# A change to a kernel

A Trainium2 kernel in raw Bass. Each change is traced through the code before it is run; then its result is given, and at the end why.

## The inputs

From the reference program:

~~~python
D_MODEL = 2048
BATCH = 1
SEQ = 256
DEPTH = 1
CHUNK = 64
D_MIX = D_MODEL
D_A = D_MIX // 2
D_B = D_MIX // 4
D_C = D_MIX - D_A - D_B
CONV_A = 3
GMLP_BLOCK = 128
HEADS_B = 4
HEAD_DIM_B = D_B // HEADS_B
CONV_C = 31
D_IN = 3 * D_A + 2 * D_B + 2 * D_C
N_EXPERTS = 32
N_GROUPS = 8
EXPERTS_PER_GROUP = N_EXPERTS // N_GROUPS
TOP_K = 2
D_EXPERT = D_MODEL // 4
MOE_BLOCK = 256
LN_EPS = 1e-5
DEEPNORM_ALPHA = (2 * DEPTH) ** 0.25
DEEPNORM_BETA = (8 * DEPTH) ** -0.25
kernel_name = "hybrid_conv_gmlp_conformer_grouped_moe_deepnorm"
_drawn_inputs = setup_inputs
def setup_inputs(seed: int = 0) -> dict:
    key = jax.random.key(seed)
    ks = jax.random.split(key, 24)
    L, D, E, F = DEPTH, D_MODEL, N_EXPERTS, D_EXPERT
    nrm = lambda k, shape, scale: jax.random.normal(k, shape, jnp.float32) * scale
    return {
        "x": nrm(ks[0], (BATCH, SEQ, D), 1.0),
        "ln_in_g": 1.0 + nrm(ks[1], (D,), 0.02),
        "ln_in_b": nrm(ks[2], (D,), 0.02),
        "w_in": nrm(ks[3], (L, D, D_IN), D ** -0.5),
        "conv_a": nrm(ks[4], (L, CONV_A, D_A), CONV_A ** -0.5),
        "gate_ws": nrm(ks[5], (L, HEADS_B, GMLP_BLOCK, GMLP_BLOCK), GMLP_BLOCK ** -0.5),
        "gate_bs": 1.0 + nrm(ks[6], (L, HEADS_B, GMLP_BLOCK), 0.1),
        "ln_v_g": 1.0 + nrm(ks[7], (L, D_B), 0.02),
        "ln_v_b": nrm(ks[8], (L, D_B), 0.02),
        "conv_c": nrm(ks[9], (L, CONV_C, D_C), CONV_C ** -0.5),
        "conv_c_b": nrm(ks[10], (L, D_C), 0.02),
        "ln_c_g": 1.0 + nrm(ks[11], (L, D_C), 0.02),
        "ln_c_b": nrm(ks[12], (L, D_C), 0.02),
        "w_out": nrm(ks[13], (L, D_MIX, D), DEEPNORM_BETA * D_MIX ** -0.5),
        "ln1_g": 1.0 + nrm(ks[14], (L, D), 0.02),
        "ln1_b": nrm(ks[15], (L, D), 0.02),
        "w_router": nrm(ks[16], (D, E), D ** -0.5),
        "b_router": nrm(ks[17], (E,), 0.01),
        "w1": nrm(ks[18], (L, E, D, F), D ** -0.5),
        "w3": nrm(ks[19], (L, E, D, F), D ** -0.5),
        "w2": nrm(ks[20], (L, E, F, D), DEEPNORM_BETA * F ** -0.5),
        "ln2_g": 1.0 + nrm(ks[21], (L, D), 0.02),
        "ln2_b": nrm(ks[22], (L, D), 0.02),
    }
def setup_inputs(seed=0):
    import zlib
    import numpy as np
    out = dict(_drawn_inputs(seed))
    spreads = {}
    factors = {'ln_v_g': 8.0,
     'ln_v_b': 14.447,
     'conv_c_b': 3.38,
     'ln_c_g': 13.762,
     'ln_c_b': 8.0,
     'ln2_g': 7.641,
     'ln2_b': 7.818}
    for name, (base, spread) in spreads.items():
        noise = np.random.default_rng([zlib.crc32(name.encode()), seed]).standard_normal(out[name].shape)
        drawn = base * np.exp(spread * noise) if base else spread * noise
        out[name] = __import__('jax').numpy.asarray(drawn.astype(out[name].dtype))
    for name, factor in factors.items():
        out[name] = (out[name] * factor).astype(out[name].dtype)
    return out
~~~

## The kernel

This version passes the check below. Parts that the changes do not touch are left out, as marked.

~~~python
from contextlib import ExitStack
import concourse.bass as bass
from concourse import mybir
P = 128
F32 = mybir.dt.float32
F32R = mybir.dt.float32r
I32 = mybir.dt.int32
ALU = mybir.AluOpType
ACT = mybir.ActivationFunctionType
AX_X = mybir.AxisListType.X
EPS = 1e-5
ALPHA = 2.0 ** 0.25
FAR = 1e30
def hybrid_layer(nc, x, ln_in_g, ln_in_b, w_in, conv_a, gate_ws, gate_bs, ln_v_g, ln_v_b,
                 conv_c, conv_c_b, ln_c_g, ln_c_b, w_out, ln1_g, ln1_b, w_router, b_router,
                 w1, w3, w2, ln2_g, ln2_b, out):
    _, SEQ, D = x.shape
    TT = SEQ // P
    KT = D // P
    TAPS_A, D_A = conv_a.shape[1:]
    TAPS_C, D_C = conv_c.shape[1:]
# ... lines 22 to 24 left out
    E = w_router.shape[1]
    FE = w1.shape[3]
    FT = FE // P
    CW = 512
    CT = CW // P
    NG, GE = 8, 4
    CAP = 64
    BLOCKS = SEQ // CAP
    PAIRS = E // 2
    NC = D // CW
    N_IN = w_in.shape[2] // CW
    N_OUT = NC
    N_MIX = N_IN + N_OUT
    STEP_UNITS = 12
    SLOTS = 8
# ... lines 40 to 47 left out
    UNITS = KT // UNIT
    U_LEN = UNIT * CW
    UNIT_FLOATS = 2 * U_LEN
# ... lines 51 to 63 left out
    with ExitStack() as ctx:
        def sb(name, shape, dt=F32):
            return ctx.enter_context(nc.sbuf_tensor(name, shape, dt))
        def sem(name):
            return ctx.enter_context(nc.semaphore(name))
# ... lines 69 to 72 left out
        slot0 = sb("slot0", [P, UNIT_FLOATS])
        area_a = sb("area_a", [P, TT, D])
        area_b = sb("area_b", [P, TT, D])
# ... lines 76 to 80 left out
        psum = ctx.enter_context(nc.psum_tensor("psum", [P, 8, CW], F32))
# ... lines 82 to 104 left out
        at = 0
# ... lines 106 to 117 left out
        ident = sb("ident", [P, P])
        ones = sb("ones", [P, P])
        mean_w = sb("mean_w", [P, P])
        before = sb("before", [P, P])
        slot_no = sb("slot_no", [P, 2 * TT, CAP])
        group_key = sb("group_key", [P, TT, NG])
        table_scratch = sb("table_scratch", [P, 2])
        fold = sb("fold", [P, E])
        b_rt = sb("b_rt", [P, E])
        stats = sb("stats", [P, TT, NC, 6])
        mv = sb("mv", [P, TT, 2])
        rstd = sb("rstd", [P, TT, 4])
        v_stats = sb("v_stats", [P, TT, 6])
        c_rstd = sb("c_rstd", [P, 2, SEQ])
        rank = sb("rank", [P, TT, (BLOCKS + 1) * E])
        gate = sb("gate", [P, TT, (BLOCKS + 1) * E])
        one_hot = sb("one_hot", [P, 2, TT, 2 * CAP])
        one_hot_t = sb("one_hot_t", [P, TT, P], F32R)
        slot_gate = sb("slot_gate", [P, 1])
        overflow = sb("overflow", [P, 1], I32)
        flat_d = area_d[:].rearrange("p k s -> p (k s)")
        y_sb = flat_d[:, 0:NC * CW].rearrange("p (b d) -> p b d", b=NC)
        y_high, y_low = (nc.alloc_sbuf_tensor_at(f"y_{name}", [P, 2, CW], F32R, offset=d_at + 4 * 2 * CW * i)
                         for i, name in enumerate(("high", "low")))
# ... lines 142 to 148 stand in the diff
        w_sums, logit_rows = (one_hot[:, 1, t, 0:2 * E].rearrange("p (r e) -> p r e", r=2) for t in range(2))
        logit_bias = one_hot[:, 0].rearrange("p t s -> p (t s)")[:, 0:TT * E]
        slots = [slot0[:], flat_g, ring[:, SLOTS - 3, :]] + [ring[:, i, :] for i in range(SLOTS - 3)]
        rows_1 = router_w[0:2 * NC, 0:CW]
        logit_part = c_rstd[:, 0, :]
        gathered = area_c[:].rearrange("p k s -> p (k s)")[:, 0:KT * P].rearrange("p (k s) -> p k s", k=KT)
        s_rt, s_g2, s_gain = sem("router_weights_loaded"), sem("ln2_rows_loaded"), sem("gain_loaded")
        s_x = [sem(f"x_loaded{t}") for t in range(TT)]
        s_small, s_ws, s_g, s_vrow, s_out = (
            sem(n) for n in ("rows_loaded", "ws_loaded", "ln_rows_loaded", "v_rows_loaded", "stored"))
        raw_loaded = [sem(f"raw_unit_loaded{i}") for i in range(UNITS)]
        s_ln, ln_turned, ln_chan_ready = sem("ln_rows_loaded_small"), sem("ln_rows_turned"), sem("ln_chan_ready")
# ... lines 161 to 167 stand in the diff
        units_done = sem("units_done")
        experts_done = sem("expert_units_done")
        drained = [sem(f"psum_drained{i}") for i in range(3)]
        extra_ready, extra_drained = sem("extra_ready"), sem("extra_drained")
        dve_step = sem("dve_step")
        var_ready, root_ready = sem("var_ready"), sem("root_ready")
        scale_ready, normed, stats_done = sem("norm_scale_ready"), sem("normed"), sem("stats_done")
# ... lines 175 to 179 left out
        x1_ready, rows_scaled = sem("scaled_x1_ready"), sem("ln1_rows_scaled")
# ... lines 181 to 189 left out
        slot_gates_ready, slot_gates_kept = sem("slot_gates_ready"), sem("slot_gates_kept")
        y_high_ready, gates_done = sem("y_high_ready"), sem("token_gates_ready")
        gather_ready, gather_drained = sem("gather_ready"), sem("gather_drained")
        silu_ready, hidden_ready = sem("silu_ready"), sem("hidden_ready")
        ht_ready, ht_drained = sem("hidden_t_ready"), sem("hidden_t_drained")
# ... lines 195 to 201 stand in the diff
        def channel_psum(n):
            return chunk_psum(n).rearrange("p b (c s) -> p (b c) s", s=SEQ)
        def spread(row):
            return row.partition_broadcast(P)
        def group_of(g, t):
            half, r = divmod(g, 2)
            rows_of = area_a[:, t, half * D // 2:(half + 1) * D // 2].rearrange("p (s k) -> p k s", s=P)
            return (area_b[:, t, g * CW:(g + 1) * CW].rearrange("p (k s) -> p k s", k=UNIT),
                    rows_of[:, r * UNIT:(r + 1) * UNIT])
        block = ctx.enter_context(nc.Block())
        @block.sync
        def _(sp):
            for t in range(TT):
                sp.dma_start(area_a[:, t, :], x[0, t * P:(t + 1) * P, :]).then_inc(s_x[t], 16)
                if t == 0:
                    for r, src in enumerate((ln_in_g, ln_in_b)):
                        sp.dma_start(ln_rows[r * KT:(r + 1) * KT, :],
                                     src.rearrange("(k p) -> k p", p=P)).then_inc(s_ln, 16)
            for u in range(N_UNITS):
                n, q = divmod(u, UNITS)
                if n < N_IN:
                    src = w_in[0][:, in_cols[n]:in_cols[n] + CW]
                else:
                    src = w_out[0][:, (n - N_IN) * CW:(n - N_IN + 1) * CW]
                if u >= UNITS:
                    sp.wait_ge(units_done, u - UNITS + 1)
                sp.dma_start(raw_unit(u), src.rearrange("(q k p) c -> q p k c", q=UNITS, p=P)[q]).then_inc(
                    raw_loaded[q], 16)
                if u == UNITS - 1:
                    sp.dma_start(area_g[:, 0, :], spread(ln_in_g)).then_inc(s_g, 16)
                    sp.dma_start(area_g[:, 1, :], spread(ln_in_b)).then_inc(s_g, 16)
            sp.wait_ge(units_done, UNITS * (N_IN + 1))
            for r, src in enumerate((ln1_g[0], ln1_b[0])):
                sp.dma_start(gain[:, r, :].rearrange("p (h k) -> p h k", h=2),
                             src.rearrange("(h p k) -> p h k", h=2, p=P)).then_inc(s_gain, 16)
            sp.wait_ge(w_sums_ready, 1)
            for r, src in enumerate((ln1_g[0], ln1_b[0])):
                sp.dma_start(rows_1[r * NC:(r + 1) * NC, :], src.rearrange("(c w) -> c w", w=CW)).then_inc(s_rows, 16)
            def load_expert_unit(m, j, pair):
                sp.dma_start(slots[m % SLOTS], half_matrix(j, pair)).then_inc(loaded[m % SLOTS], 16)
            def half_matrix(j, pair):
                part, i = divmod(j, 2)
                return (w1, w3, w2)[part // 2][0, 2 * pair + i].rearrange("(h p r) d -> h p (r d)", h=2, p=P)[part % 2]
            def unit_used(it, j):
                if j < STEP_UNITS - 2:
                    sp.wait_ge(experts_done, (STEP_UNITS - 1) * it + j // 2 * 2 + 2)
                else:
                    sp.wait_ge(y_ready, NC * it + NC)
            load_expert_unit(0, 0, 0)
            sp.wait_ge(y_b_done, 1)
            sp.wait_ge(yc_done, CT)
            load_expert_unit(1, 1, 0)
            load_expert_unit(2, 2, 0)
            sp.wait_ge(units_done, N_UNITS - 2)
            load_expert_unit(3, 3, 0)
            sp.wait_ge(units_done, N_UNITS)
# ... lines 258 to 275 stand in the diff
                with sp.Fori(1, BLOCKS) as b:
                    with sp.Fori(0, PAIRS // TWO) as i2:
                        for n in range(TWO * STEP_UNITS):
# ... lines 279 to 300 stand in the diff
            nc.gpsimd.memset(mean_w[:], 1.0 / D_C).then_inc(consts, 1)
            pool.wait_ge(consts, 1)
            nc.gpsimd.affine_select(out=ident[:], in_=ones[:], compare_op=ALU.is_equal, fill=0.0, base=0,
                                    pattern=[[-1, P]], channel_multiplier=1).then_inc(consts, 1)
            nc.gpsimd.affine_select(out=before[:], in_=ones[:], compare_op=ALU.is_gt, fill=0.0, base=0,
                                    pattern=[[1, P]], channel_multiplier=-1).then_inc(consts, 1)
            nc.gpsimd.iota(slot_no[:], pattern=[[0, 2 * TT], [1, CAP]], base=1, channel_multiplier=0,
# ... lines 308 to 314 left out
            def input_low(k):
                pool.wait_ge(in_high, TT * k + 1)
                tiles = slice(4 * k, 4 * k + 4)
                nc.gpsimd.tensor_tensor(in_part[1][:, tiles, 0:P], area_d[:, tiles, 0:P],
                                        in_part[0][:, tiles, 0:P].bitcast(F32), ALU.subtract).then_inc(in_low_pool, 1)
            input_low(0)
            for k in range(1, GROUPS):
# ... lines 322 to 333 stand in the diff
            pe.wait_ge(consts, CONSTS)
            def turn_rows(ready, t):
                for g in range(KT // 4):
                    if g % 2 == 0:
                        pe.wait_ge(ready, 2 * t + g // 2 + 1)
                    for j in range(4):
                        k = 4 * g + j
                        mm = pe.transpose(psum[:, 4 * t + g, j * P:(j + 1) * P],
                                          area_b[:, t, k * P:(k + 1) * P], ident[:])
                    mm.then_inc(extra_ready, 1)
            pe.wait_ge(s_ln, 16 * 2)
            pe.transpose(psum[:, 7, 0:2 * KT], ln_rows, ident[0:2 * KT, 0:2 * KT]).then_inc(ln_turned, 1)
            turn_rows(normed, 0)
            pe.wait_ge(ln_chan_ready, 1)
            turn_rows(normed, 1)
# ... lines 349 to 403 left out
            pe.transpose(psum[:, 6, CT * ROWS:CT * ROWS + 2 * KT], ln_rows,
                         ident[0:2 * KT, 0:2 * KT]).then_inc(extra_ready, 1)
# ... lines 406 to 439 left out
            def turn_sums(c):
# ... lines 441 to 446 left out
                for t in range(TT):
# ... lines 448 to 453 left out
                    for j in range(CT):
                        at = c * CW + j * P
# ... lines 456 to 478 left out
            def spread_rows(c):
# ... lines 480 to 483 left out
                elif c >= 2:
                    pe.wait_ge(x1_ready, c - 1)
                for r in range(2):
                    one_row = ident[0:2 * NC, r * NC + c:r * NC + c + 1].to_broadcast([2 * NC, P])
# ... lines 488 to 508 left out
            def arrived(i2, s, j):
                fills = TWO * STEP_UNITS // SLOTS
                pair = [STEP_UNITS * s + j // 2 * 2 + i for i in range(2)]
                if j % 2 == 0:
                    for n in pair:
                        pe.wait_ge(loaded[n % SLOTS], 16 * fills * i2 + 16 * (n // SLOTS + 1))
                return [slots[n % SLOTS] for n in pair]
            def combine(it, c):
                if c == 0:
                    pe.wait_ge(gt_drained, it + 1)
                    pe.wait_ge(y_drained, NC * it + 2)
                else:
                    pe.wait_ge(y_drained, NC * it + c + 1)
                    pe.wait_ge(comb_added, NC * it + c)
                for t in range(TT):
                    pe.matmul(psum[:, 4 + t, :], one_hot_t[:, t, :], y_high[:, c % 2, :], start=True, stop=False)
                    mm = pe.matmul(psum[:, 4 + t, :], one_hot_t[:, t, :], y_low[:, c % 2, :], start=False, stop=True)
                mm.then_inc(comb_ready, 1)
            def combine_last(c):
                it = PAIRS - 1
                if c == 0:
                    pe.wait_ge(gt_drained, it + 1)
                pe.wait_ge(y_drained, NC * it + c + 1)
# ... lines 532 to 540 stand in the diff
                for t in range(TT):
                    mm = pe.matmul(psum[:, 3, 0:2], one_hot[:, b, t, :], gate[:, t, bass.ds(2 * it, 2)],
                                   start=t == 0, stop=t == TT - 1)
                mm.then_inc(slot_gates_ready, 1)
            def step(i2, s, behind, ahead, first=False, last=False):
                it = TWO * i2 + s
                for j in range(2 * UNITS):
                    if j < UNITS:
                        pe.wait_ge(gather_drained, 4 * it + j + 1)
                    w = [half.rearrange("p (k f) -> p k f", f=CW) for half in arrived(i2, s, j)]
                    for k in range(UNIT):
                        kk = UNIT * (j % UNITS) + k
                        r = kk % (2 * UNIT)
                        for i in range(2):
                            mm = pe.matmul(psum[i * CAP:(i + 1) * CAP, j // UNITS, :],
                                           gathered[:, kk, i * CAP:(i + 1) * CAP], w[i][:, r, :],
                                           start=kk == 0, stop=kk == KT - 1)
                    mm.then_inc(experts_done, 1)
                    if j == 1:
# ... lines 560 to 562 left out
                        if first:
# ... lines 564 to 569 left out
                    if first and 3 <= j < 3 + NC:
# ... lines 571 to 576 left out
                for f in range(FT):
                    mm = pe.transpose(psum[:, 0, f * P:(f + 1) * P], hidden[:, f * P:(f + 1) * P], ident[:])
                mm.then_inc(ht_ready, 1)
                for t in range(TT):
                    mm = pe.transpose(psum[:, 1, t * P:(t + 1) * P], one_hot[:, s, t, :], ident[:])
                mm.then_inc(gt_ready, 1)
                pe.wait_ge(ht_drained, it + 1)
                if behind:
# ... lines 585 to 594 stand in the diff
                                           hidden_t[:, f, i * CAP:(i + 1) * CAP], w[i][:, f % 2, c, :],
                                           start=f == 0, stop=f == FT - 1)
                        if f == FT - 1:
                            mm.then_inc(y_ready, 1)
                    if f < FT - 1:
                        mm.then_inc(experts_done, 1)
            pe.wait_ge(onehot_ready, 1)
            for g in range(2):
                pe.wait_ge(normed, 2 * TT + TT * (g + 1))
# ... lines 604 to 611 stand in the diff
                pe.wait_ge(onehot_ready, PAIRS + 1)
                pe.wait_ge(ht_drained, PAIRS)
                pe.wait_ge(gt_drained, PAIRS)
                pe.wait_ge(comb_added, NC * PAIRS)
                gather(PAIRS, 0, 0)
                gather(PAIRS, 0, 1)
                with pe.Fori(PAIRS // TWO, BLOCKS * PAIRS // TWO) as i2:
                    for s in range(TWO):
                        pe.wait_ge(comb_added, NC * (TWO * i2 + s))
                        pe.wait_ge(gt_drained, TWO * i2 + s)
# ... lines 622 to 630 stand in the diff
            for r, src in enumerate((conv_c_b, ln_c_g, ln_c_b)):
                act.dma_start(rows[TAPS_C + r:TAPS_C + r + 1, :], src).then_inc(s_small, 16)
            for h in range(2):
                act.dma_start(rows[ROW_A + h * TAPS_A:ROW_A + (h + 1) * TAPS_A, :],
                              conv_a[0][:, h * CW:(h + 1) * CW]).then_inc(s_small, 16)
            act.dma_start(ws_raw[:], gate_ws[0].rearrange("h i j -> i h j")).then_inc(s_ws, 16)
            act.dma_start(b_rt[:], spread(b_router)).then_inc(s_vrow, 16)
            act.dma_start(w_rt, w_router.rearrange("(k p) e -> p k e", p=P)).then_inc(s_rt, 16)
            def root(n, t):
                act.wait_ge(var_ready, n)
                act.activation(rstd[:, t, 1], rstd[:, t, 0], ACT.Sqrt).then_inc(root_ready, 1)
            def normalise_tile(t):
                act.wait_ge(scale_ready, t + 1)
                for h in range(2):
                    cols = slice(h * D // 2, (h + 1) * D // 2)
                    act.activation(area_b[:, t, cols], area_a[:, t, cols], ACT.Identity,
                                   scale=rstd[:, t, 2:3], bias=rstd[:, t, 3:4]).then_inc(normed, 1)
            def normalise_group(g):
                for t in range(TT):
                    dst, src = group_of(g, t)
                    act.activation(dst, src, ACT.Identity,
                                   scale=rstd[:, t, 2:3], bias=rstd[:, t, 3:4]).then_inc(normed, 1)
# ... lines 653 to 659 left out
            def input_plain(g):
                t, k = divmod(4 * g, KT)
                act.wait_ge(extra_ready, g + 1)
                for j in range(4):
                    ins = act.activation(area_d[:, k + j, t * P:(t + 1) * P], psum[:, g, j * P:(j + 1) * P],
                                         ACT.Identity, scale=ln_chan[:, 0, k + j:k + j + 1],
                                         bias=ln_chan[:, 1, k + j:k + j + 1])
                ins.then_inc(h_cm_ready[1], 1)
            def input_high(g):
# ... lines 669 to 671 left out
                at = slice(k, k + 4), slice(t * P, (t + 1) * P)
                act.activation(in_part[0][:, at[0], at[1]], area_d[:, at[0], at[1]], ACT.Copy).then_inc(in_high, 1)
# ... lines 674 to 678 left out
            for r, src in enumerate((ln1_g[0], ln1_b[0])):
                act.dma_start(ln_rows[r * KT:(r + 1) * KT, :],
                              src.rearrange("(k p) -> k p", p=P)).then_inc(s_ln, 16)
# ... lines 682 to 691 left out
            def load_rows():
                act.wait_ge(h0_ready, 2 * TT)
                act.dma_start(v_rows[:, 0, :], spread(ln_v_g[0])).then_inc(s_vrow, 16)
                act.dma_start(v_rows[:, 1, :], spread(ln_v_b[0])).then_inc(s_vrow, 16)
                act.dma_start(gate_shift, spread(gate_bs[0])).then_inc(s_vrow, 16)
# ... lines 697 to 721 left out
            def silu_c():
                act.wait_ge(c_norm, 1)
                for c in range(CT):
                    act.activation(area_d[:, 12 + c, :], yc[:, c, :], ACT.Silu,
                                   scale=chan[:, c, TAPS_C + 1:TAPS_C + 2],
                                   bias=chan[:, c, TAPS_C + 2:TAPS_C + 3]).then_inc(yc_done, 1)
# ... lines 728 to 782 left out
            act.wait_ge(scale_ready, TT * 2)
            for g in range(UNITS // 2):
                normalise_group(g)
            def keep_gathered(it, groups):
                for g in groups:
                    act.wait_ge(gather_ready, 4 * it + g + 1)
                    for k in range(4 * g, 4 * g + 4):
                        ins = act.activation(gathered[:, k, :], psum[:, 2 + g % 2, k % 4 * P:(k % 4 + 1) * P],
                                             ACT.Identity, scale=gain[:, 0, k:k + 1], bias=gain[:, 1, k:k + 1])
                    ins.then_inc(gather_drained, 1)
            def keep_y_high(it, c):
                act.wait_ge(y_ready, NC * it + c + 1)
                if c >= 2:
                    act.wait_ge(comb_ready, NC * it + c - 1)
                act.activation(y_high[:, c % 2, :], psum[:, 4 + c, :], ACT.Copy).then_inc(y_high_ready, 1)
            def keep_y_last(c):
                act.wait_ge(y_ready, NC * (PAIRS - 1) + c + 1)
                act.activation(y_sb[:, c, :], psum[:, 4 + c, :], ACT.Copy).then_inc(y_drained, 1)
            def keep_slot_gates(it):
                act.wait_ge(slot_gates_ready, it + 1)
                act.activation(slot_gate[0:CAP], psum[0:CAP, 3, 0:1], ACT.Copy)
                act.activation(slot_gate[CAP:P], psum[CAP:P, 3, 1:2], ACT.Copy).then_inc(slot_gates_kept, 1)
            def step(it, behind, ahead):
# ... lines 806 to 813 left out
                act.wait_ge(experts_done, (STEP_UNITS - 1) * it + UNITS)
# ... lines 815 to 818 left out
                act.activation(hidden_t, psum[:, 0, :].rearrange("p (f s) -> p f s", f=FT),
                               ACT.Copy).then_inc(ht_drained, 1)
                act.wait_ge(gt_ready, it + 1)
                act.activation(one_hot_t[:], psum[:, 1, 0:TT * P].rearrange("p (t s) -> p t s", t=TT),
# ... lines 823 to 827 left out
            for it in range(PAIRS):
                step(it, it > 0, it < PAIRS - 1)
# ... lines 830 to 833 left out
            with act.If(more > 0):
                keep_gathered(PAIRS, (0, 1))
                with act.Fori(PAIRS, BLOCKS * PAIRS) as it:
                    step(it, False, True)
                    for c in range(NC):
                        keep_y_high(it, c)
                act.nop()
# ... lines 841 to 849 stand in the diff
            steps = [0]
            def link(ins):
                steps[0] += 1
                ins.then_inc(dve_step, 1)
                dve.wait_ge(dve_step, steps[0])
            def variance(t):
                v.tensor_scalar(rstd[:, t, 0], mv[:, t, 1], EPS, None, ALU.add).then_inc(var_ready, 1)
            def inverse_root(n, t):
                dve.wait_ge(root_ready, n)
                link(v.reciprocal(rstd[:, t, 2], rstd[:, t, 1]))
            def norm_scale(n, one):
                inverse_root(n, one)
                v.scalar_tensor_tensor(out=rstd[:, one, 3], in0=mv[:, one, 0], scalar=-1.0, in1=rstd[:, one, 2],
                                       op0=ALU.mult, op1=ALU.mult).then_inc(scale_ready, one.stop - one.start)
            def scale_shift(t, h):
                dve.wait_ge(s_g, 32)
                cols = slice(h * D // 2, (h + 1) * D // 2)
                dst = area_b[:, t, cols]
                dve.wait_ge(normed, 2 * t + h + 1)
                link(v.tensor_tensor(dst, dst, area_g[:, 0, cols], ALU.mult))
                v.tensor_tensor(dst, dst, area_g[:, 1, cols], ALU.add).then_inc(h0_ready, 1)
            for t in range(TT):
                dve.wait_ge(s_x[t], 16)
                for c in range(NC):
                    link(v.bn_stats(stats[:, t, c, :], area_a[:, t, c * CW:(c + 1) * CW]))
# ... lines 875 to 880 left out
            def input_low(q):
                tiles = slice(4 * q, 4 * q + 4)
                dve.wait_ge(in_high, TT * (q + 1))
                v.tensor_tensor(in_part[1][:, tiles, P:SEQ], area_d[:, tiles, P:SEQ],
                                in_part[0][:, tiles, P:SEQ].bitcast(F32), ALU.subtract).then_inc(in_low, 1)
            def input_plain(g):
                t, k = divmod(4 * g, KT)
                dve.wait_ge(extra_ready, g + 1)
                for j in range(4):
                    ins = v.tensor_scalar(area_d[:, k + j, t * P:(t + 1) * P],
                                          psum[:, g, j * P:(j + 1) * P], ln_chan[:, 0, k + j:k + j + 1],
                                          ln_chan[:, 1, k + j:k + j + 1], ALU.mult, ALU.add)
                ins.then_inc(h_cm_ready[0], 1)
            def low(u):
                dve.wait_ge(high_ready, u + 1)
                v.tensor_tensor(w_low[u % UNITS][:], raw_unit(u), w_high[u % SPLITS][:].bitcast(F32),
                                ALU.subtract).then_inc(low_ready, 1)
# ... lines 898 to 915 left out
            def conv_c_taps(first, end):
                for k in range(first, end):
                    for c in range(CT):
# ... lines 919 to 921 left out
                        src = glu[:, c, k:k + SEQ]
                        if k == 0:
                            ins = v.tensor_scalar(yc[:, c, :], src, tap, chan[:, c, TAPS_C:TAPS_C + 1],
                                                  ALU.mult, ALU.add)
                        else:
                            ins = v.scalar_tensor_tensor(out=yc[:, c, :], in0=src, scalar=tap, in1=yc[:, c, :],
                                                         op0=ALU.mult, op1=ALU.add)
                        ins.then_inc(conv_c_step, 1)
# ... lines 930 to 936 left out
            def v_normalise():
# ... lines 938 to 940 left out
                v.tensor_scalar(v_tm[:, 1, :], v_ps[:, 1, :], mv[:, 1, 0:1], rstd[:, 1, 2:3],
                                ALU.subtract, ALU.mult).then_inc(drained[2], 1)
# ... lines 943 to 945 left out
                v.tensor_tensor(v_tm, v_tm, v_rows[:, 1:2, :].to_broadcast([P, TT, CW]),
                                ALU.add).then_inc(vn_ready, 1)
            def gate_b():
# ... lines 949 to 951 left out
                v.tensor_tensor(work[:, :, P:SEQ], z[:, :, P:SEQ], gate_shift, ALU.add).then_inc(z_used, 1)
                dve.wait_ge(z_used, 1)
                dve.wait_ge(drained[0], 2)
                v.tensor_tensor(area_d[:, 8:12, :], work, u_cm, ALU.mult).then_inc(y_b_done, 1)
            def norm_c_difference():
# ... lines 957 to 959 left out
                v.tensor_tensor(sigm, yc, yc, ALU.mult).then_inc(c_sq, 1)
            def norm_c():
                dve.wait_ge(c_var, 1)
                v.tensor_scalar(c_rstd[:, 0, :], psum[:, 7, 0:SEQ], EPS, None, ALU.add).then_inc(c_varused, 1)
                dve.wait_ge(root_ready, 4)
                link(v.reciprocal(c_rstd[:, 0, :], c_rstd[:, 1, :]))
                v.tensor_tensor(yc, yc, c_rstd[:, 0:1, :].to_broadcast([P, CT, SEQ]), ALU.mult).then_inc(c_norm, 1)
            def router_weights():
# ... lines 968 to 973 left out
                v.tensor_reduce(w_sums[:, 1, :], w_rt.rearrange("p k e -> p e k"), AX_X,
                                ALU.add).then_inc(w_sums_ready, 1)
            def gated_input(a):
# ... lines 977 to 979 left out
                v.tensor_tensor(gated_x[:, :, PAD_A:], plain, channel_psum(n + 1), ALU.mult).then_inc(drained[2], 1)
                dve.wait_ge(drained[2], 2 + a)
                dve.wait_ge(y_b_done, 1)
            def conv_a_taps(a, begin, end):
                first = CT * TAPS_A * a
                for k in range(begin, end):
                    for c in range(CT):
# ... lines 987 to 989 left out
                        src = gated_x[:, c, k:k + SEQ]
                        if k == 0:
                            ins = v.tensor_scalar(work[:, c, :], src, tap, None, ALU.mult)
                        else:
                            ins = v.scalar_tensor_tensor(out=work[:, c, :], in0=src, scalar=tap, in1=work[:, c, :],
# ... lines 995 to 1007 left out
            def residual(n):
                cols = slice((n - N_IN) * CW, (n - N_IN + 1) * CW)
# ... lines 1010 to 1112 left out
            for t in range(TT):
                ins = v.scalar_tensor_tensor(out=small[:, t * E:(t + 1) * E], in0=psum[:, 5, t * E:(t + 1) * E],
# ... lines 1115 to 1118 left out
            ins.then_inc(logits_fixed, 1)
# ... lines 1120 to 1124 left out
            NGT = TT * NG
            for e in range(GE):
# ... lines 1127 to 1129 left out
                if e > 0:
                    ins = v.tensor_tensor(beats[:, :, e, 0:e], s4[:, :, e:e + 1].to_broadcast([P, NGT, e]),
# ... lines 1132 to 1135 left out
            scores, first, scratch = (rt_2[:, 2 * TT * E + n * NGT:2 * TT * E + (n + 1) * NGT] for n in range(3))
# ... lines 1137 to 1145 left out
            v.scalar_tensor_tensor(out=g4(picks), in0=g4(wins), scalar=GE - 2.5,
                                   in1=first.unsqueeze(2).to_broadcast([P, NGT, GE]),
                                   op0=ALU.is_ge, op1=ALU.mult).then_inc(picks_ready, 1)
# ... lines 1149 to 1158 left out
            for g in range(UNITS // 2, UNITS):
                for t in range(TT):
                    dst, src = group_of(g, t)
                    v.tensor_scalar(dst, src, rstd[:, t, 2:3], rstd[:, t, 3:4], ALU.mult, ALU.add).then_inc(
# ... lines 1163 to 1166 left out
            v.tensor_scalar(overflow[:], best[:, 0:1], float(CAP), None, ALU.is_gt).then_inc(flag_ready, 1)
# ... lines 1168 to 1170 left out
            for b in range(BLOCKS + 1):
                ins = v.tensor_tensor(gate[:, :, b * E:(b + 1) * E], t2(small),
                                      best.unsqueeze(2).to_broadcast([P, TT, E]), ALU.mult)
            ins.then_inc(gates_done, 1)
# ... lines 1175 to 1180 left out
            def hide(it):
                dve.wait_ge(silu_ready, it + 1)
                dve.wait_ge(slot_gates_kept, it + 1)
                dve.wait_ge(experts_done, (STEP_UNITS - 1) * it + 2 * UNITS)
                for h in range(2):
                    cols = slice(h * CW // 2, (h + 1) * CW // 2)
                    ins = v.scalar_tensor_tensor(out=hidden[:, cols].rearrange("p (r n) -> p n r", r=2),
# ... lines 1188 to 1191 left out
                ins.then_inc(hidden_ready, 1)
            def keep_y_low(before_it, c):
                dve.wait_ge(y_high_ready, NC * before_it + c + 1)
                v.tensor_tensor(y_low[:, c % 2, :], psum[:, 4 + c, :], y_high[:, c % 2, :].bitcast(F32),
                                ALU.subtract).then_inc(y_drained, 1)
            def add_combined(it, c, at, done):
                dve.wait_ge(comb_ready, NC * it + c + 1)
                cols = slice(c * CW, (c + 1) * CW)
                v.tensor_tensor(area_a[:, 0, cols], area_a[:, 0, cols], psum[:, at, :], ALU.add)
                v.tensor_tensor(area_a[:, 1, cols], area_a[:, 1, cols], psum[:, at + 1, :],
                                ALU.add).then_inc(comb_added, 1)
                if done:
                    dve.wait_ge(comb_added, NC * it + c + 1)
                    v.bn_stats(stats[:, 0, c, :], area_a[:, 0, cols])
                    v.bn_stats(stats[:, 1, c, :], area_a[:, 1, cols]).then_inc(stats_done, 1)
            def lows_and_adds(it, before_it, done):
# ... lines 1208 to 1213 left out
                add_combined(it, 2, 4, done)
                add_combined(it, 3, 4, done)
            def scaled_x1(c):
                dve.wait_ge(rows_spread, c + 1)
                if c < NC // 2:
                    dve.wait_ge(normed, 2 * TT + UNITS // 2 * TT)
                cols = slice(c * CW, (c + 1) * CW)
                b = 4 + 2 * (c % 2)
                for t in range(TT):
                    ins = v.scalar_tensor_tensor(out=area_a[:, t, cols], in0=area_a[:, t, cols], scalar=mv[:, t, 0:1],
                                                 in1=psum[:, b, :], op0=ALU.subtract, op1=ALU.mult)
                link(ins)
                for t in range(TT):
                    ins = v.scalar_tensor_tensor(out=area_a[:, t, cols], in0=area_a[:, t, cols],
                                                 scalar=scale1[:, t:t + 1], in1=psum[:, b + 1, :],
                                                 op0=ALU.mult, op1=ALU.add)
                ins.then_inc(x1_ready, 1)
            for it in range(PAIRS):
                if it < PAIRS - 1:
                    place_ahead(it, it % 2, it > 0)
                if it == 0:
                    for c in range(NC):
                        scaled_x1(c)
                    dve.wait_ge(x1_ready, NC)
# ... lines 1238 to 1248 stand in the diff
                    for s in range(TWO):
                        it = TWO * i2 + s
                        place_ahead(it, s, True)
                        hide(it)
# ... lines 1253 to 1272 stand in the diff
def kernel(**inputs):
    import numpy as _np
    import concourse.bacc as _bacc
    from concourse import mybir as _mybir
    from concourse.bass_utils import run_bass_kernel_spmd as _run
# ... lines 1278 to 1288 left out
~~~

## The check

Each version is built for the chip and then run in the instruction-level simulator with its race detector on. The run must end, and the outputs must be finite and agree with the reference within bounds. A version can fail by a data race, a semaphore race, a deadlock, NaN or inf, wrong values, a read of memory that it has not written, or a refusal by the build. The simulator fills memory that was never written with NaN and refuses most reads of bytes that still belong to an earlier tile. The race detector takes semaphore waits and drains, with what follows from them, as order. Queue order serves between TensorE's matmuls and transposes, except in the row-tile case below; on another engine it does not order a compute instruction's write after an earlier compute instruction's read, whatever the distance. It also counts as data races, when nothing orders them, two engines on one PSUM bank and 32-partition quadrant, reads included; two matmuls from different row tiles of one tiling mode into one bank and quadrant; and two Pool instructions in which different Q7 cores both read or both write the same 16 partitions, the cores being counted from each operand's start partition. A wait on an engine's compute instruction covers its earlier compute instructions. Most reads of SBUF or PSUM bytes last written under another tensor's name are refused, padding included.

## Change 1, to the kernel above

~~~diff
--- before.py
+++ after.py
@@ -142,7 +142,6 @@
         silu_h, hidden, hidden_2, rt_2 = (flat_d[:, n * CW:(n + 1) * CW] for n in (4, 5, 6, 7))
         hidden_t = hidden_2.rearrange("p (f s) -> p f s", f=FT)
         rt = rt_2.rearrange("p (n w) -> p n w", w=TT * E)
-        ln2_scale, ln2_shift = slot0[:, 0:D], slot0[:, D:2 * D]
         router_w = sb("router_w", [P, 2 * KT * E])
         w_rt, w_scaled = (router_w[:, n * KT * E:(n + 1) * KT * E].rearrange("p (k e) -> p k e", k=KT)
                           for n in range(2))
@@ -161,7 +160,8 @@
         h_cm_ready = [sem(f"h_channel_major_ready{i}") for i in range(2)]
         in_low_pool = sem("in_low_pool_ready")
         loaded = [sem(f"expert_half_loaded{i}") for i in range(SLOTS)]
-        s_tail = sem("last_rows_loaded")
+        s_wide, s_third = sem("last_wide_rest_loaded"), sem("last_third_chunk_rest_loaded")
+        s_tail = [sem(f"last_chunk_rows_loaded{f}") for f in range(FT)]
         high_ready, low_ready = sem("high_ready"), sem("low_ready")
         in_high, in_low = sem("in_high_ready"), sem("in_low_ready")
         consts = sem("consts_ready")
@@ -195,7 +195,8 @@
         gt_ready, gt_drained = sem("onehot_t_ready"), sem("onehot_t_drained")
         y_ready, y_drained = sem("y_ready"), sem("y_drained")
         comb_ready, comb_added = sem("combined_ready"), sem("combined_added")
-        y_out, y_out_scaled, y_out_pool = sem("y_out"), sem("y_out_scaled"), sem("y_out_pool")
+        y_out, comb_first, tail_rows = sem("y_out"), sem("last_combined_first_tile"), sem("ln2_rows_spread")
+        first_added = sem("last_combined_first_tile_added")
         def chunk_psum(n):
             b = 2 * (n % 3)
             return psum[:, b:b + 2, :]
@@ -258,18 +259,36 @@
             for m in range(4, SLOTS):
                 load_expert_unit(m, m, 0)
             N_HALVES = PAIRS * STEP_UNITS
-            for m in range(SLOTS, N_HALVES - 2):
+            LAST = N_HALVES - 4
+            for m in range(SLOTS, LAST):
                 unit_used((m - SLOTS) // STEP_UNITS, (m - SLOTS) % STEP_UNITS)
                 load_expert_unit(m, m % STEP_UNITS, m // STEP_UNITS)
-            unit_used(PAIRS - 1, STEP_UNITS - 1 - SLOTS)
-            for r in range(2):
-                for m in range(N_HALVES - 2, N_HALVES):
-                    at = slice(r * D, (r + 1) * D)
-                    sp.dma_start(slots[m % SLOTS][:, at], half_matrix(m % STEP_UNITS, PAIRS - 1)[:, at]).then_inc(
-                        loaded[m % SLOTS] if r == 0 else s_tail, 16)
-            def load_ln2_rows():
-                for r, src in enumerate((ln2_g[0], ln2_b[0])):
-                    sp.dma_start(slot0[:, r * D:(r + 1) * D], spread(src)).then_inc(s_g2, 16)
+                if m == 2 * STEP_UNITS:
+                    sp.wait_ge(x1_ready, NC)
+                    for r, src in enumerate((ln2_g[0], ln2_b[0])):
+                        sp.dma_start(rows_1[r * NC:(r + 1) * NC, :],
+                                     src.rearrange("(c w) -> c w", w=CW)).then_inc(s_g2, 16)
+            def w2_columns(i, h, first, end):
+                rows_of = w2[0, E - 2 + i].rearrange("(h p r) d -> h p r d", h=2, p=P)[h]
+                return rows_of[:, :, first * CW:end * CW]
+            unit_used(PAIRS - 1, (LAST - SLOTS) % STEP_UNITS)
+            for h in range(2):
+                for i in range(2):
+                    n = (LAST + i) % SLOTS
+                    sp.dma_start(slots[n].rearrange("p (h r d) -> p h r d", h=2, r=2)[:, h],
+                                 w2_columns(i, h, 0, 2)).then_inc(loaded[n] if h == 0 else s_wide, 16)
+            unit_used(PAIRS - 1, (LAST + 2 - SLOTS) % STEP_UNITS)
+            n = (LAST + 2) % SLOTS
+            for h in range(2):
+                for i in range(2):
+                    sp.dma_start(slots[n].rearrange("p (i h r d) -> p i h r d", i=2, h=2, r=2)[:, i, h],
+                                 w2_columns(i, h, 2, 3)).then_inc(loaded[n] if h + i == 0 else s_third, 16)
+            n = (LAST + 3) % SLOTS
+            for f in range(FT):
+                h, r = divmod(f, 2)
+                for i in range(2):
+                    sp.dma_start(slots[n].rearrange("p (i h r d) -> p i h r d", i=2, h=2, r=2)[:, i, h, r],
+                                 w2_columns(i, h, 3, 4)[:, r]).then_inc(loaded[n] if f + i == 0 else s_tail[f], 16)
             sp.wait_ge(flag_ready, 1)
             more = sp.value_load(overflow[0:1, 0:1], min_val=0, max_val=1)
             with sp.If(more > 0):
@@ -279,22 +298,15 @@
                             s, j = divmod(n + STEP_UNITS - SLOTS, STEP_UNITS)
                             unit_used(PAIRS * b + TWO * i2 + (s - 1), j)
                             load_expert_unit(n, n % STEP_UNITS, TWO * i2 + n // STEP_UNITS)
-                sp.wait_ge(y_ready, NC * PAIRS * BLOCKS)
-                load_ln2_rows()
                 sp.nop()
             with sp.Else():
-                unit_used(PAIRS - 1, STEP_UNITS - SLOTS)
-                load_ln2_rows()
                 sp.nop()
-            for t in range(TT):
-                for h in range(2):
-                    if 2 * t + h < 2 * TT - 1:
-                        sp.wait_ge(y_out, 2 * t + h + 1)
-                    else:
-                        sp.wait_ge(y_out_pool, 1)
-                    cols = slice(h * D // 2, (h + 1) * D // 2)
+            for c in range(NC):
+                cols = slice(c * CW, (c + 1) * CW)
+                for t in range(TT):
+                    sp.wait_ge(y_out, TT * c + t + 1)
                     sp.dma_start(out[0, t * P:(t + 1) * P, cols], area_b[:, t, cols]).then_inc(s_out, 16)
-            sp.wait_ge(s_out, 16 * 2 * TT)
+            sp.wait_ge(s_out, 16 * NC * TT)
         @block.gpsimd
         def _(pool):
             nc.gpsimd.memset(ones[:], 1.0).then_inc(consts, 1)
@@ -322,12 +334,6 @@
                 input_low(k)
             pool.wait_ge(s_rows, 16 * 2)
             nc.gpsimd.tensor_scalar(rows_1, rows_1, ALPHA, None, ALU.mult).then_inc(rows_scaled, 1)
-            pool.wait_ge(normed, 2 * TT + UNITS // 2 * TT + 1)
-            pool.wait_ge(s_g2, 16 * 2)
-            last = area_b[:, TT - 1, D // 2:]
-            nc.gpsimd.tensor_tensor(last, last, ln2_scale[:, D // 2:], ALU.mult).then_inc(y_out_scaled, 1)
-            pool.wait_ge(y_out_scaled, 1)
-            nc.gpsimd.tensor_tensor(last, last, ln2_shift[:, D // 2:], ALU.add).then_inc(y_out_pool, 1)
         CONSTS = 9
         @block.tensor
         def _(pe):
@@ -532,9 +538,42 @@
                 if c >= 2:
                     pe.wait_ge(comb_added, NC * it + c - 1)
                 for t in range(TT):
-                    mm = pe.matmul(psum[:, 2 * (c % 2) + t, :], one_hot_t[:, t, :].bitcast(F32), y_sb[:, c, :],
-                                   start=True, stop=True)
-                mm.then_inc(comb_ready, 1)
+                    pe.matmul(psum[:, 2 * (c % 2) + t, :], one_hot_t[:, t, :].bitcast(F32), y_sb[:, c, :],
+                              start=True, stop=True).then_inc(comb_first if t == 0 else comb_ready, 1)
+            def last_w2(i2, s):
+                wide = [half.rearrange("p (f c d) -> p f c d", f=FT, c=2) for half in arrived(i2, s, 2 * UNITS)]
+                pe.wait_ge(s_wide, 16 * 2)
+                for c in range(2):
+                    for f in range(FT):
+                        for i in range(2):
+                            mm = pe.matmul(psum[i * CAP:(i + 1) * CAP, 4 + c, :],
+                                           hidden_t[:, f, i * CAP:(i + 1) * CAP], wide[i][:, f, c, :],
+                                           start=f == 0, stop=f == FT - 1)
+                    mm.then_inc(y_ready, 1)
+                narrow = [both.rearrange("p (i f d) -> p i f d", i=2, f=FT)
+                          for both in arrived(i2, s, 2 * UNITS + 2)]
+                for c in range(2, NC):
+                    if c == 2:
+                        combine_last(0)
+                        pe.wait_ge(s_third, 16 * 3)
+                    for f in range(FT):
+                        if c == NC - 1:
+                            pe.wait_ge(s_tail[f], 16 if f == 0 else 16 * 2)
+                        if c == NC - 1 and f == 1:
+                            combine_last(1)
+                        if c == NC - 1 and f == FT - 1:
+                            combine_last(2)
+                        for i in range(2):
+                            mm = pe.matmul(psum[i * CAP:(i + 1) * CAP, 4 + c, :],
+                                           hidden_t[:, f, i * CAP:(i + 1) * CAP], narrow[c - 2][:, i, f, :],
+                                           start=f == 0, stop=f == FT - 1)
+                            if c == 2 and 2 * f + i < 3:
+                                mm.then_inc(experts_done, 1)
+                    mm.then_inc(y_ready, 1)
+                combine_last(NC - 1)
+            def tail_spread(b, r, c):
+                one_row = ident[0:2 * NC, r * NC + c:r * NC + c + 1].to_broadcast([2 * NC, P])
+                pe.matmul(psum[:, b, :], one_row, rows_1, start=True, stop=True).then_inc(tail_rows, 1)
             def slot_gates(it, b):
                 pe.wait_ge(gather_drained, 4 * it + 2)
                 pe.wait_ge(gates_done, 1)
@@ -585,10 +624,11 @@
                     pe.wait_ge(comb_added, NC * it)
                 if first:
                     pe.wait_ge(x1_ready, NC)
+                if last:
+                    last_w2(i2, s)
+                    return
                 for f in range(FT):
                     w = [half.rearrange("p (r c d) -> p r c d", r=2, c=NC) for half in arrived(i2, s, 2 * UNITS + f)]
-                    if last and f == FT - 1:
-                        pe.wait_ge(s_tail, 16 * 2)
                     for c in range(NC):
                         for i in range(2):
                             mm = pe.matmul(psum[i * CAP:(i + 1) * CAP, 4 + c, :],
@@ -604,8 +644,6 @@
                 gather(0, 0, g)
             for it in range(PAIRS):
                 step(it // TWO, it % TWO, it > 0, it < PAIRS - 1, it == 0, it == PAIRS - 1)
-            for c in range(NC):
-                combine_last(c)
             pe.wait_ge(flag_ready, 1)
             more = pe.value_load(overflow[0:1, 0:1], min_val=0, max_val=1)
             with pe.If(more > 0):
@@ -622,9 +660,21 @@
                         step(i2, s, False, True)
                         for c in range(NC):
                             combine(TWO * i2 + s, c)
-                pe.nop()
+                pe.wait_ge(comb_added, NC * PAIRS * BLOCKS)
             with pe.Else():
                 pe.nop()
+            pe.wait_ge(s_g2, 16 * 2)
+            pe.wait_ge(comb_added, NC * PAIRS - 1)
+            tail_spread(0, 0, 0)
+            tail_spread(1, 0, 1)
+            pe.wait_ge(y_drained, NC * PAIRS)
+            tail_spread(4, 1, 0)
+            tail_spread(5, 1, 1)
+            pe.wait_ge(comb_added, NC * PAIRS)
+            tail_spread(2, 0, 2)
+            tail_spread(6, 1, 2)
+            tail_spread(3, 0, 3)
+            tail_spread(7, 1, 3)
         @block.scalar
         def _(act):
             act.dma_start(rows[0:TAPS_C, :], conv_c[0]).then_inc(s_small, 16)
@@ -841,9 +891,6 @@
             with act.Else():
                 act.nop()
             root(5, slice(0, TT))
-            act.wait_ge(scale_ready, TT * 3)
-            act.activation(area_b[:, TT - 1, D // 2:], area_a[:, TT - 1, D // 2:], ACT.Identity,
-                           scale=rstd[:, TT - 1, 2:3], bias=rstd[:, TT - 1, 3:4]).then_inc(normed, 1)
         @block.vector
         def _(dve):
             v = nc.vector
@@ -1238,11 +1285,28 @@
                 if it > 0:
                     lows_and_adds(it - 1, it - 1, False)
                 hide(it)
-            for c in range(NC):
-                add_combined(PAIRS - 1, c, 2 * (c % 2), True)
-            dve.wait_ge(stats_done, NC)
+            def add_last(c):
+                cols = slice(c * CW, (c + 1) * CW)
+                for t in range(TT):
+                    if t == 0:
+                        dve.wait_ge(comb_first, c + 1)
+                    else:
+                        dve.wait_ge(comb_ready, NC * (PAIRS - 1) + c + 1)
+                    ins = v.tensor_tensor(area_a[:, t, cols], area_a[:, t, cols], psum[:, 2 * (c % 2) + t, :], ALU.add)
+                    if t == 0:
+                        ins.then_inc(first_added, 1)
+                        dve.wait_ge(first_added, c + 1)
+                    else:
+                        ins.then_inc(comb_added, 1)
+                        dve.wait_ge(comb_added, NC * (PAIRS - 1) + c + 1)
+                    ins = v.bn_stats(stats[:, t, c, :], area_a[:, t, cols])
+                ins.then_inc(stats_done, 1)
             more = dve.value_load(overflow[0:1, 0:1], min_val=0, max_val=1)
+            for c in range(NC - 1):
+                add_last(c)
             with dve.If(more > 0):
+                add_last(NC - 1)
+                dve.wait_ge(stats_done, NC)
                 dve.wait_ge(gt_ready, PAIRS)
                 place(PAIRS, 0)
                 with dve.Fori(PAIRS // TWO, BLOCKS * PAIRS // TWO) as i2:
@@ -1253,20 +1317,25 @@
                         lows_and_adds(it, it - 1, True)
                 dve.wait_ge(stats_done, NC * (PAIRS * (BLOCKS - 1) + 1))
             with dve.Else():
-                dve.nop()
+                add_last(NC - 1)
+                dve.wait_ge(stats_done, NC)
             for t in range(TT):
                 link(v.bn_aggr(mv[:, t, :], stats[:, t]))
             variance(slice(0, TT))
-            dve.wait_ge(s_g2, 16 * 2)
-            for m in range(2 * TT - 1):
-                t, h = divmod(m, 2)
-                cols = slice(h * D // 2, (h + 1) * D // 2)
-                link(v.scalar_tensor_tensor(out=area_b[:, t, cols], in0=area_a[:, t, cols], scalar=mv[:, t, 0:1],
-                                            in1=ln2_scale[:, cols], op0=ALU.subtract, op1=ALU.mult))
-                if m == 0:
+            for c, (g_bank, b_bank) in enumerate(((0, 4), (1, 5), (2, 6), (3, 7))):
+                cols = slice(c * CW, (c + 1) * CW)
+                dve.wait_ge(tail_rows, (1, 2, 5, 7)[c])
+                for t in range(TT):
+                    ins = v.scalar_tensor_tensor(out=area_b[:, t, cols], in0=area_a[:, t, cols], scalar=mv[:, t, 0:1],
+                                                 in1=psum[:, g_bank, :], op0=ALU.subtract, op1=ALU.mult)
+                link(ins)
+                if c == 0:
                     norm_scale(6, slice(0, TT))
-                v.scalar_tensor_tensor(out=area_b[:, t, cols], in0=area_b[:, t, cols], scalar=rstd[:, t, 2:3],
-                                       in1=ln2_shift[:, cols], op0=ALU.mult, op1=ALU.add).then_inc(y_out, 1)
+                    dve.wait_ge(scale_ready, TT * 3)
+                dve.wait_ge(tail_rows, (3, 4, 6, 8)[c])
+                for t in range(TT):
+                    v.scalar_tensor_tensor(out=area_b[:, t, cols], in0=area_b[:, t, cols], scalar=rstd[:, t, 2:3],
+                                           in1=psum[:, b_bank, :], op0=ALU.mult, op1=ALU.add).then_inc(y_out, 1)
 _INS = ["x", "ln_in_g", "ln_in_b", "w_in", "conv_a", "gate_ws", "gate_bs", "ln_v_g", "ln_v_b", "conv_c",
         "conv_c_b", "ln_c_g", "ln_c_b", "w_out", "ln1_g", "ln1_b", "w_router", "b_router", "w1", "w3", "w2",
         "ln2_g", "ln2_b"]
~~~

### Trace

1. Hunks in order.
- The `ln2_scale`/`ln2_shift` views of `slot0` go.
- `s_tail` becomes four semaphores; `s_wide` and `s_third` are new.
- `y_out_scaled` and `y_out_pool` go; `comb_first`, `tail_rows` and `first_added` come.
- SP: loop ends at `LAST`, ln2 rows go to `rows_1` at m=24, and the last four slots load by columns. Stores go per chunk and tile.
- Pool: tail multiply and add go.
- PE: `combine_last` increments twice, `last_w2` replaces the last f loop, and eight `tail_spread` matmuls fill banks 0-7.
- ACT: the final `activation` goes.
- DVE: `add_last`, an earlier `value_load`, and a tail reading ln2 from PSUM.

2. Last loads. PAIRS=16, so N_HALVES=192 and LAST=188. Slots are 188%8=4, then 5, 6, 7. Slots 4 and 5 held m=180,181 (j=0,1 of step 15). `unit_used(15, 0)` waits `experts_done` ≥ 165+2, after both j=0 and j=1 matmuls, which share this pair. `unit_used(15, 2)` waits 169 and covers slots 6 and 7. The loop's last trip, m=187, waits `y_ready` ≥ 60 for it=14, j=11. No slot is overwritten early.

3. Layout. A slot has 4096 floats. Wide: (h r d) with d=1024; source `[:, :, 0:1024]` is [128,2,1024]. PE reads (f c d) with 4·2·512, and f=2h+r. The old loop used half f//2 and row f%2, the same row h·256+2p+r. Narrow: (i h r d) with d=512 is 4096, read as (i f d); `narrow[0]` is slot 6, columns 2, and `narrow[1]` is slot 7, columns 3. The tail source `[:, r]` is [128,512], like its destination. Values agree.

4. Are the load counts right? `arrived(7, 1, 8)`: pair 20,21, slots 4,5, wait 16·21+16·3=384. Slot 4 fills at m=4,12,...,188, which is 24 fills, 384. Each last slot gives `loaded[n]` exactly one 16: h==0, h+i==0, or f+i==0. `s_wide` gets 32 and 32 is waited. `s_third` gets 48, waited as 16·3. `s_tail[0]` gets 16 and the others 32, matching `16 if f == 0 else 16 * 2`. Every wait is for the full total of its semaphore, so no partial DMA count can satisfy it. This is what the Trainium skill on DMA asks: only the full increment means landed.

5. `experts_done` per step is 8+3=11. In `last_w2`, `2 * f + i < 3` fires at (0,0), (0,1), (1,0): three. `y_ready` rises at c=0,1,2,3: four, to 64. In the overflow branch SP waits 165+10 before refilling slots 4 and 5; that is the second c=2 matmul, after all wide reads. Slots 6 and 7 wait `y_ready` 64. That closes the reuse.

6. PE banks in the last step. The Y groups write 4,5,6,7. The step waits `comb_added` ≥ 60 first, so step 14's readers of 4-7 are finished. `combine_last(0)` writes 0,1 after `gt_drained` 16 and `y_drained` 61; ACT is in order, so its reads of banks 0, 1 and 3 are covered. `combine_last(1)` writes 2,3 in the middle of bank 7's group. Does its `start=True` clear that group? The Trainium skill on PSUM says the clear covers only the written bank, so bank 7 keeps its partial sum. `combine_last(2)` returns to 0,1 after `comb_added` ≥ 61, `combine_last(3)` to 2,3 after 62.

7. Can these waits cycle? `combine_last(0)` needs `keep_y_last(0)`, needing `y_ready` 61, issued before. `combine_last(2)`, at c=3 f=3, needs `y_drained` 63 (c=2 already issued) and DVE's `add_last(0)`, which needs `comb_first` 1 and `comb_ready` 61, both from `combine_last(0)`. `combine_last(3)` needs y of c=3, issued before it. No cycle. The ACT call site of `keep_y_last` is left out; its body shows the waits.

8. `y_sb` overlaps `y_high`/`y_low`. Now ACT writes chunk 0 while PE still multiplies. PE reads `hidden_t` (block 6 of `flat_d`), while `y_sb` is blocks 0-3. Reads of `y_high` for it=14 precede `comb_added` 60. Disjoint and ordered.

9. DVE. `value_load` now precedes `stats_done`. `overflow` is written by DVE; afterwards `scaled_x1` runs `link(ins)` and DVE waits `x1_ready`, which covers that write. `add_last(c)`: t=0 waits `comb_first` c+1, adds, waits `first_added`, runs bn_stats; t=1 waits 60+c+1 on both `comb_ready` and `comb_added`. For c=3, `comb_added` reaches 64. Both branches call `add_last(3)`. Overflow total of `stats_done`: 4+48·4=196=4·49, as waited.

10. ln2 rows. At m=24 SP waits `x1_ready` 4. That rises in DVE's it=0, needing only step 0's loads, already issued. It follows `rows_spread` 4, so PE's reads of the old `rows_1`, and Pool's scaling before them, are past. All eight partitions by 512 columns are written, under the same `router_w` tensor. PE waits `s_g2` 32 before reading. Left-out code after step 0 that might read these bytes cannot be seen; the printed code shows none.

11. `tail_spread`. `comb_added` ≥ 63 means `add_last(2)` has read banks 0,1; the spreads write 0,1. `y_drained` 64 means ACT has read 4-7; the spreads write 4,5. `comb_added` 64 frees 2,3; then 2,6,3,7. The sequence gives 1: g0 bank 0, 2: g1 bank 1, 3: b0 bank 4, 4: b1 bank 5, 5: g2 bank 2, 6: b2 bank 6, 7: g3 bank 3, 8: b3 bank 7. DVE's thresholds (1,2,5,7) and (3,4,6,8) with the bank pairs match. Overflow waits 64+192=256 first. All start in row 0 with K=8, so no second row tile appears.

12. DVE tail. Each instruction has one PSUM input and one SBUF tensor input, legal. `link(ins)` separates stage one from the in-place stage two, covering both t. `rstd[:, t, 2]` comes from the linked reciprocal, and `scale_ready` reaches 6, as waited. The first write of `area_b` follows `tail_rows` 1, thus all gather reads of PE. `mv` was linked at bn_aggr.

13. Stores. `y_out` rises 8 times in order c, t; SP waits 2c+t+1. `s_out` totals 16·8, as waited. The removed ACT and Pool work leaves no waiter: nobody printed awaits the last `normed`, and `y_out_pool` is gone.

14. Weighing. The counts, slots and banks all close. The riskiest new access is PE refilling banks 0 and 1 before the last add; `pe.wait_ge(comb_added, NC * PAIRS - 1)` closes it. The DMA into `rows_1` is next, held by `sp.wait_ge(x1_ready, NC)`. The forecast is a pass, with the residual risk in the left-out lines.

Verdict before the run: it passes the check (chance of passing: 87 in 100).

### Result

The version passed the check. It also gave the right result on a Trainium2 chip.

## Why change 1 passed

A near version deadlocked:

~~~text
DeadlockException: Deadlock detected!
simulate(): machine quiescent with 25 timeline(s) still parked — deadlock:
  Core 0: DVE waits for an instruction of its own.
  The program has branches, so an instruction said to be still to come may never run.
  Core 0: DVE is stuck at I-9057 (BNStats, kernel.py:1300): dve_step (Sem146) is 73 and must be >= 74. DVE I-9064 (BNStatsAggregate, kernel.py:1321) would add 1, but comes 4 instructions after this wait, on the same engine; 6 more instructions would add to it.
  Core 0: PE is stuck at I-6719 (Matm
~~~

From that version to this one:

~~~diff
--- before.py
+++ after.py
@@ -197,4 +197,5 @@
         comb_ready, comb_added = sem("combined_ready"), sem("combined_added")
         y_out, comb_first, tail_rows = sem("y_out"), sem("last_combined_first_tile"), sem("ln2_rows_spread")
+        first_added = sem("last_combined_first_tile_added")
         def chunk_psum(n):
             b = 2 * (n % 3)
@@ -1294,5 +1295,6 @@
                     ins = v.tensor_tensor(area_a[:, t, cols], area_a[:, t, cols], psum[:, 2 * (c % 2) + t, :], ALU.add)
                     if t == 0:
-                        link(ins)
+                        ins.then_inc(first_added, 1)
+                        dve.wait_ge(first_added, c + 1)
                     else:
                         ins.then_inc(comb_added, 1)
~~~

The easiest place to break is `add_last(NC - 1)`, which is emitted twice: once under `dve.If(more > 0)` and once under `dve.Else()`. Only one of the two runs. `link` takes its target from the Python counter `steps[0]`, which advances at every emission, whether or not the branch runs. This rule comes from the code; the message warns that "The program has branches".

The near version called `link(ins)` on the first tile's add. Its message fits exactly. The `If` copy took number 73 and the `Else` copy took 74. The run that took `Else` had made only 72 increments before it, so its own add brought `dve_step` to 73, while the `BNStats` behind it waited for 74. The next increment, at `BNStatsAggregate`, comes later on the same engine, so DVE waited for its own instruction. PE's wait is cut off in the message; it was likely waiting on `comb_added`.

The passing version uses `ins.then_inc(first_added, 1)` and `dve.wait_ge(first_added, c + 1)`. Three straight-line calls bring `first_added` to 3, and whichever branch runs makes it 4, which both copies wait for. `comb_added` (64) and `stats_done` (4) are likewise fixed by `c`, not by emission order. The later `link` calls stay aligned because the added branch code no longer touches `steps[0]`.

The trace in hindsight. The forecast was right. Step 9 came nearest to deciding it: it saw that "Both branches call add_last(3)" and counted `comb_added` to 64 and `stats_done` to 196. It did not carry `first_added` through the two branches or say why a `link` there would hang, so the real risk was closed only in part. Step 7 closed the PE, ACT and DVE cycle but not DVE waiting on itself, and step 14 ranked other places as riskiest. Step 7 rested on the left-out call site of `keep_y_last`, and step 10 on left-out code that might read `rows_1`. The passing run settles both doubts for the path it took. Which overflow path the passing run took is not printed.

To carry over. When a helper that waits on a build-time running count is emitted in both arms of a runtime branch, count the increments that each arm really executes against the number its wait and all later waits demand. A target computed from the chunk index stays the same in both arms.
